# A change to a kernel

A Trainium2 kernel in raw Bass. Each change is traced through the code before it is run; then its result is given, and at the end why.

## The inputs

From the reference program:

~~~python
D_MODEL = 1024
BATCH = 1
SEQ = 256
DEPTH = 2
D_MIX = D_MODEL
HG_WIDTH = D_MIX // 2
HG_HEAD_DIM = 128
HG_HEADS = HG_WIDTH // HG_HEAD_DIM
HG_CHUNK = 64
NSA_WIDTH = D_MIX - HG_WIDTH
NSA_HEAD_DIM = 64
NSA_HEADS = NSA_WIDTH // NSA_HEAD_DIM
NSA_KV_GROUPS = 2
NSA_HPG = NSA_HEADS // NSA_KV_GROUPS
CMP_BLOCK = 32
CMP_STRIDE = 16
CMP_HIDDEN = 128
SLC_BLOCK = 64
SLC_TOPK = 16
SLC_LOCAL = 2
WINDOW = 512
Q_BLOCK = 64
N_BUCKETS = 32
MAX_DISTANCE = 128
D_FF = ((8 * D_MODEL // 3 + 255) // 256) * 256
ALPHA = (2.0 * DEPTH) ** 0.25
BETA = (8.0 * DEPTH) ** -0.25
KV_W = NSA_KV_GROUPS * NSA_HEAD_DIM
SPLIT_SIZES = (HG_WIDTH, HG_WIDTH, HG_WIDTH, HG_WIDTH, NSA_WIDTH, KV_W, KV_W, KV_W, KV_W, KV_W, KV_W, 3 * NSA_HEADS)
D_IN = sum(SPLIT_SIZES)
NEG = -1e30
BIG = 1e9
PLE_DIM = 256
Q_BLOCK_2 = 128
EPS = 1e-6
MLA_HEADS = 8
MLA_Q_RANK = 256
MLA_KV_RANK = 128
MLA_NOPE = 64
MLA_ROPE = 32
MLA_V = 64
ROPE_THETA = 10000.0
DIFF_HEADS = 4
DIFF_QK = 64
DIFF_V = 128
def setup_inputs(seed=0):
    out = dict(first_inputs(seed))
    for name, value in second_inputs(seed + 1).items():
        if name != "x":
            out[name + "_2"] = value
    return out
def setup_inputs(seed=0):
    import zlib
    import numpy as np
    out = dict(_drawn_inputs(seed))
    spreads = {}
    factors = {'hg_lb_param': 3.218,
     'hg_norm_w': 8.0,
     'cmp_pos_k': 8.0,
     'cmp_pos_v': 8.0,
     'rel_bias': 6.722,
     'g_q_lora_2': 8.0,
     'g_kv_lora_2': 7.511,
     'g_mla_q_2': 8.0,
     'g_mla_k_2': 8.0,
     'lam_q2_2': 6.424,
     'lam_k2_2': 3.379,
     'g_win_q_2': 7.715,
     'g_win_k_2': 8.0,
     'conv_b_2': 4.36,
     'g_ple_in_2': 5.563}
    for name, (base, spread) in spreads.items():
        noise = np.random.default_rng([zlib.crc32(name.encode()), seed]).standard_normal(out[name].shape)
        drawn = base * np.exp(spread * noise) if base else spread * noise
        out[name] = jnp.asarray(drawn.astype(out[name].dtype))
    for name, factor in factors.items():
        out[name] = (out[name] * factor).astype(out[name].dtype)
    return out
~~~

## The kernel

This version passes the check below. Parts that the changes do not touch are left out, as marked.

~~~python
from contextlib import ExitStack
import numpy as np
import concourse.bass as bass
from concourse import mybir
F32 = mybir.dt.float32
F32R = mybir.dt.float32r
ACT = mybir.ActivationFunctionType
ALU = mybir.AluOpType
AX = mybir.AxisListType
P = 128
S = 256
T = S // P
D = 1024
KT = D // P
FF = 2816
FT = FF // P
L = 2
HD = 4
NEG = -1e30
GELU_SCALE = -2.0 * (2.0 / np.pi) ** 0.5
ALPHA = (2.0 * L) ** 0.25
RING = 7
UNIT = 1024
NH = 8
LEVELS = [64, 32, 16, 8, 4, 2, 1]
HG_STEPS = ["cross"] + [f"level{s}" for s in LEVELS]
PAIRED = [0, 4, 1, 5, 2, 6, 3, 7]
# ... lines 28 to 62 left out
N2 = len(UNITS2)
WORK = [4, 5, 6, 7]
# ... lines 65 to 68 left out
def banks1(layer):
    out, turn = [], [0]
    def work(*names, banks=WORK):
        for name in names:
            out.append((name, banks[turn[0] % len(banks)]))
            turn[0] += 1
# ... lines 75 to 80 left out
    if layer == 0:
        work("rev")
    work("xt10", "xt11")
# ... lines 84 to 91 stand in the diff
    work("hf1")
    out.append(("hidk", 0))
    work("nq2")
# ... lines 95 to 120 left out
def banks2():
    out, turn = [], [0]
    def work(*names):
        for name in names:
            out.append((name, WORK[turn[0] % 4]))
            turn[0] += 1
# ... lines 127 to 155 left out
    work("yt00", "yt01", "yt10", "yt11", *[f"gu{i}" for i in range(FT)])
    out.extend([("down0", 0), ("down1", 2)])
# ... lines 158 to 163 stand in the diff
    def __init__(self, block, reg):
        self.block, self.reg = block, reg
        self.index = block * L + reg
class Count:
    def __init__(self, sem, per_layer, before=0):
        self.sem, self.per, self.before = sem, per_layer, before
        self.seen = [0, 0]
    def __call__(self, at, n):
# ... lines 172 to 174 left out
        return self.sem, at.reg * self.per[at.block] + (base + n)
# ... lines 176 to 178 left out
        self.use = []
# ... lines 180 to 186 left out
    def bank(self, at, name):
        return self.use[at.index][name][0]
    def value(self, at, name, plus):
        return self.use[at.index][name][1] + plus
    def full(self, at, name):
        return self.full_sem[self.bank(at, name)], self.value(at, name, 1)
    def free(self, at, name):
        return self.free_sem[self.bank(at, name)], self.value(at, name, 1)
    def read(self, at, name):
        return self.free_sem[self.bank(at, name)], self.value(at, name, 2)
    def fills(self, at, name):
        return self.full_sem[self.bank(at, name)], 1
    def frees(self, at, name):
        return self.free_sem[self.bank(at, name)], 1
PER_LAYER = dict(
    act_step=(10, 13), dve_step=(37, 89), pool_step=(0, 2),
    x_hi=(10, 20), x_ready=(8, 6), mean=(4, 0), rstd=(4, 0), y_part=(4, 0),
# ... lines 204 to 216 left out
    ple_sig=(0, 4), ple_done=(0, 4),
)
LO = [("dve", 0, 5), ("dve", 1, 5), ("pool", 0, 2), ("dve", 2, 5), ("dve", 3, 5), ("pool", 1, 2), ("dve", 4, 5)]
# ... lines 220 to 222 left out
PARAM1 = dict(lbp=(0, 8), layer=(8, 1), gnorm=(9, 1), pos=(10, 32), w2k=(42, 64), w2v=(106, 64))
N_PARAM1 = 170
# ... lines 225 to 231 stand in the diff
    n_units = [N1, N2]
    total_units = L * (N1 + N2)
    with ctx:
        top = [nc.sbuf_base + (-nc.sbuf_base) % 64]
        def sb(name, shape, dtype=F32, at=None, line=None):
            size = 4 * int(np.prod(shape[1:]))
            if line is not None:
                top[0] += (line - top[0]) % 512
            if at is None:
                at = top[0]
                top[0] += size + (-size) % 64
            assert at + size <= nc.sbuf_usable_end, (name, at + size)
            return nc.alloc_sbuf_tensor_at(name, shape, dtype, offset=at)
        def sem(name):
            return ctx.enter_context(nc.semaphore(name))
        bank = [ctx.enter_context(nc.psum_tensor(f"bank{b}", [P, 512], F32)) for b in range(8)]
# ... lines 248 to 250 left out
        W_LINE = (top[0] - 4 * RING * UNIT) % 512
        x = sb("x", [P, T, D])
        x_t_hi = sb("x_t_hi", [P, KT, S], F32R, line=W_LINE - 64)
        x_t_lo = sb("x_t_lo", [P, KT, S], F32R)
        o_base = top[0]
# ... lines 256 to 262 left out
        ones = sb("ones", [P, P])
# ... lines 264 to 268 left out
        param1 = sb("param1", [P, N_PARAM1])
        rows_at = top[0]
        rows1 = sb("rows1", [P, 2, D])
        bias = sb("bias", [P, NH, 384])
        bias_c = sb("bias_c", [P, T, NH, 16])
        one = 4 * D
# ... lines 275 to 348 left out
        cn = sb("cn", [P, T, 384], at=pt_at)
# ... lines 350 to 362 left out
        gs2 = sb("gs2", [P, 2, S], at=gl_at + one // 2)
        hs2 = sb("hs2", [P, 2, S], at=gl_at + one)
# ... lines 365 to 382 stand in the diff
        def par1(name):
            a, n = PARAM1[name]
            return param1[:, a:a + n]
# ... lines 386 to 388 left out
        ident = const("ident")
# ... lines 390 to 397 stand in the diff
        for name, per in PER_LAYER.items():
            c[name] = Count(sem(name), per, before.get(name, 0))
        unit_begun = Count(sem("unit_begun"), (N1, N2), RING)
        hi_done = Count(sem("hi_done"), (N1, N2))
        lo_dve = Count(sem("lo_dve"), (N1 // RING * 5, N2 // RING * 5), 5)
        lo_pool = Count(sem("lo_pool"), (N1 // RING * 2, N2 // RING * 2), 2)
        x_hi, x_ready = c["x_hi"], c["x_ready"]
# ... lines 405 to 411 stand in the diff
        params2_loaded = Count(sem("params2_loaded"), (0, 16), 16)
        embedding_loaded = Count(sem("embedding_loaded"), (0, 16))
        norm_rows_loaded = Count(sem("norm_rows_loaded"), (32, 0))
# ... lines 415 to 420 stand in the diff
            return x_ready(at, 0 if t else -2 if at.index <= L else -1)
# ... lines 422 to 431 left out
        def read_p(act, at, i):
            act.wait_ge(*banks.full(at, f"p{i}"))
            if i >= 2:
# ... lines 435 to 437 left out
                else:
                    act.wait_ge(*c["p_used"](at, j + 1 - j // NH))
# ... lines 440 to 475 left out
        class Step:
# ... lines 477 to 485 left out
            def end(self, name):
                assert self.n == PER_LAYER[name][self.at.block], (name, self.at.block, self.n)
        block = ctx.enter_context(nc.Block())
        @block.sync
        def _(sp):
            def stream_unit(u, i):
                return sp.dma_start(raw[:, i, :], stream[u].rearrange("a p n -> (a p) n")).then_inc(raw_full[i], 16)
            def load_x(t):
                sp.dma_start(x[:, t, :], x_in[t * P:(t + 1) * P]).then_inc(x_in_sem[t], 16)
            load_x(0)
            sp.dma_start(ident, consts_in[:, 0:P]).then_inc(ident_in_sem, 16)
            for i in range(RING):
                stream_unit(slice(i, i + 1), i)
                if i == 0:
                    sp.dma_start(onehot[:], onehot_in).then_inc(small_in, 16)
# ... lines 501 to 527 stand in the diff
                self.eng, self.part = eng, part
            def start(self, at):
                self.at, self.next = at, RING - 1 if at.index else 0
            def upto(self, end):
                for u in range(self.next, end):
                    i = u % RING
                    if self.part == "hi":
                        self.eng.wait_ge(*unit_landed(self.at, u))
                        self.eng.wait_ge(*unit_begun(self.at, u - RING + 2))
                        self.eng.activation(w_hi[:, i, :], raw[:, i, :], ACT.Copy).then_inc(hi_done.sem, 1)
                    elif LO[i][0] == self.part:
                        self.eng.wait_ge(*hi_done(self.at, u + 1))
                        self.eng.tensor_tensor(w_lo[:, i, :], raw[:, i, :], w_hi[:, i, :].bitcast(F32),
                                               ALU.subtract).then_inc(
                            (lo_pool if self.part == "pool" else lo_dve).sem, 1)
                self.next = max(self.next, end)
            def ahead(self, u):
                self.upto(u + RING)
# ... lines 546 to 549 left out
        def _(pe):
            def use_unit(at, u):
                pe.wait_ge(*lo_taken(at, u))
            def feature_major(at, u, target, hi, lo, kts, begin=True, w0=0, k0=0, rounded=None, split=None):
# ... lines 554 to 556 left out
                for n in range(0, kts, 4):
                    if rounded:
                        rounded(n // 4)
                    for k, (a, b) in enumerate(((w_hi, hi), (w_lo, hi), (w_hi, lo))):
                        if k == 2 and split:
                            split(n // 4)
                        for kt in range(n, n + 4):
                            mm = pe.matmul(target, a[:, i, w0 + kt * P:w0 + (kt + 1) * P], b[:, k0 + kt, :],
                                           start=kt + k == 0, stop=k == 2 and kt == kts - 1)
# ... lines 566 to 577 stand in the diff
                            for (target, c0, cn) in targets[t]:
                                mm = pe.matmul(target, a[:, kt0 + j, t * P:(t + 1) * P],
                                               b[:, i, j * width + c0:j * width + c0 + cn],
                                               start=first and j + k == 0,
                                               stop=last and j == kts - 1 and k == 2)
                                if not begun:
                                    mm.then_inc(unit_begun.sem, 1)
                                    begun = True
                    ends.append(mm)
                return ends
            def token_split(at, units, t, targets, hi, lo, kt0, kts, width, first, last, rounded=None, split=None):
                for n, u in enumerate(units):
                    if rounded:
                        rounded(n)
                    ends = token_major(at, u, targets, hi, lo, kt0 + n * kts, kts, width,
                                       first and n == 0, last and n == len(units) - 1, [t], (n == 0) == (t == 0),
                                       (lambda: split(n)) if split else None)
                return ends[0]
            def tile_turned(at, name, t, source, arrived):
                for h in range(2):
                    arrived(h)
                    pe.wait_ge(*banks.free(at, f"{name}{t}{h}"))
                    b = bank[banks.bank(at, f"{name}{t}{h}")]
                    for k in range(4):
                        mm = pe.transpose(b[:, k * P:(k + 1) * P], source[:, t, (4 * h + k) * P:(4 * h + k + 1) * P], ident)
                    mm.then_inc(*banks.fills(at, f"{name}{t}{h}"))
# ... lines 604 to 610 left out
            def wide(b0):
                return [[(bank[b0 + 2 * t + h][:], h * 512, 512) for h in range(2)] for t in range(T)]
            def tile_parts(at, name, t, first):
                return (lambda h: pe.wait_ge(*x_hi(at, first + 2 * t + h + 1)),
                        lambda h: pe.wait_ge(*banks.read(at, f"{name}{t}{h}")))
            def feed_forward(at, uid, hidden_hi, hidden_lo, yt_first):
                def rounded(h):
                    for t in range(T):
                        tile_parts(at, "yt", t, yt_first)[0](h)
                def split(h):
                    for t in range(T):
                        tile_parts(at, "yt", t, yt_first)[1](h)
                for i in range(FT):
# ... lines 624 to 626 left out
                    feature_major(at, uid[f"gate{i}"], b[:, 0:S], x_t_hi, x_t_lo, KT,
                                  rounded=rounded if i == 0 else None, split=split if i == 0 else None)
# ... lines 629 to 640 left out
            def last_down(at, uid, hidden_hi, hidden_lo):
                for t in range(T):
                    for n, k in enumerate(range(FT - TAIL, FT)):
                        pe.wait_ge(*c["h_hi"](at, k + 1))
                        ends = token_major(at, uid[f"down{k}"], wide(0), hidden_hi, hidden_lo, k % TAIL, 1, D, False,
                                           k == FT - 1, [t], (n == 0) == (t == 0),
                                           lambda: pe.wait_ge(*c["h_lo"](at, k + 1)))
# ... lines 648 to 668 stand in the diff
                        pe.wait_ge(*banks.free(at, name))
# ... lines 670 to 683 stand in the diff
                        pe.wait_ge(*banks.free(at, name))
# ... lines 685 to 783 left out
                def nsa_weigh(i):
                    kind, h = i // NH, PAIRED[i % NH]
# ... lines 786 to 803 left out
                def nsa_tick(k):
# ... lines 805 to 810 left out
                    if k < NH:
# ... lines 812 to 819 stand in the diff
                nsa_tick(1)
# ... lines 821 to 955 left out
            def second_block(at):
# ... lines 957 to 985 left out
                    rounded, split = tile_parts(at, "xt", t, 0)
# ... lines 987 to 1121 left out
                for i in range(24):
                    b = BRANCHES[i % 3]
                    pe.wait_ge(*banks.free(at, f"br{i}"))
                    if i < 3:
                        pe.wait_ge(*x_hi(at, 8 + 2 * i))
                    def split(n):
                        pe.wait_ge(*banks.read(at, f"ot{2 * b}"))
                        pe.wait_ge(*banks.read(at, f"ot{2 * b + 1}"))
# ... lines 1130 to 1143 left out
                for t in range(T):
                    pe.wait_ge(*banks.free(at, f"pp{t}"))
                    token_split(at, [uid["pp0"], uid["pp1"]], t, wide(0), pe_hi, pe_lo, 0, 1, D, True, True
# ... lines 1147 to 1162 stand in the diff
                second_block(Layer(1, l))
        @block.scalar
        def _(act):
            step = Step(act, c["act_step"])
            split = Splitter(act, "hi")
            def load_params(at):
                if at.index:
                    act.wait_ge(*x_ready(at, 0))
                act.dma_start(param1[:], param1_in[at.reg]).then_inc(params_loaded.sem, 16)
            def load_norm_rows(at, which):
                act.wait_ge(*(x_ready(at, 4) if which else c["no_ready"](at, 1)))
                act.dma_start(rows1[:], bass.AP(rows1_in.tensor, (2 * at.reg + which) * 2 * D, [[0, P], [D, 2], [1, D]])
                              ).then_inc(norm_rows_loaded.sem, 16)
            def load_gain(at, n):
# ... lines 1177 to 1180 left out
                elif at.reg:
# ... lines 1182 to 1193 stand in the diff
            def read_bank(at, name, target, source, func=ACT.Copy):
                act.wait_ge(*banks.full(at, name))
                act.activation(target, source(bank[banks.bank(at, name)]), func).then_inc(*banks.frees(at, name))
# ... lines 1197 to 1204 left out
            def first_block(at):
                uid = place(UNITS1)
                split.start(at)
                step.start(at)
# ... lines 1209 to 1217 stand in the diff
                def query(h):
# ... lines 1219 to 1246 left out
                act.wait_ge(setup_pool, POOL_SETUP)
# ... lines 1248 to 1253 left out
                act.wait_ge(*banks.read(at, "hi"))
# ... lines 1255 to 1257 left out
                act.activation(lbc[:, 20:28], lbc[:, 20:28], ACT.Exp).then_inc(c["lb_exp"].sem, 1)
# ... lines 1259 to 1274 stand in the diff
                act.wait_ge(*banks.full(at, "vv"))
# ... lines 1276 to 1413 left out
                round_tile(after, "xt", 0, 0)
# ... lines 1415 to 1418 left out
                round_tile(after, "xt", 1, 2)
# ... lines 1420 to 1468 left out
            def second_block(at):
# ... lines 1470 to 1601 left out
                for i in range(FT):
# ... lines 1603 to 1610 left out
                    act.activation(hs2_hi[:, i % TAIL, :], hs2[:, i % 2, :], ACT.Copy).then_inc(c["h_hi"].sem, 1)
                act.wait_ge(*c["conv_ready"](at, FT))
                act.dma_start(param2[:], param2_in[at.reg + 1]).then_inc(params2_loaded.sem, 16)
# ... lines 1614 to 1617 left out
                round_tile(at, "zt", 0, 16)
                rms_stats(at, 2, 1)
# ... lines 1620 to 1626 stand in the diff
                            act.wait_ge(*banks.full(at, f"pg{t}"))
                        if n >= 2:
                            act.wait_ge(*c["ple_done"](at, n - 1))
                        act.activation(ple[:, n % 2, :], bank[n][:], ACT.Sigmoid).then_inc(c["ple_sig"].sem, 1)
                embedding_gate(0)
                if at.reg + 1 < L:
# ... lines 1633 to 1637 left out
                    round_tile(after, "xt", 0, 0)
                    embedding_gate(1)
                    act.preload_act_table_set("natural_log_exp_and_others")
                    rms_stats(after, 0, 1)
# ... lines 1642 to 1649 stand in the diff
            for l in range(L):
                second_block(Layer(1, l))
        @block.vector
        def _(dve):
# ... lines 1654 to 1677 left out
            def rest_of_bank(at, name, hi_count, hi, target):
# ... lines 1679 to 1692 stand in the diff
                    v = x[:, t, h * 512:h * 512 + 512]
# ... lines 1694 to 1705 left out
                for h in range(2):
                    cols = slice(h * 512, h * 512 + 512)
# ... lines 1708 to 1714 left out
                for h in range(2):
                    cols = slice(h * 512, h * 512 + 512)
                    dve.scalar_tensor_tensor(x[:, t, cols], y1[:, t, cols], stat[:, 8 + t:9 + t], rows1[:, 1, cols],
                                             ALU.mult, ALU.add).then_inc(x_ready.sem, 1)
            def first_block(at):
                uid = place(UNITS1)
# ... lines 1721 to 1735 stand in the diff
                a0, a1 = par1("lbp")[:, 0:4], par1("lbp")[:, 4:8]
# ... lines 1737 to 1739 left out
                dve.tensor_tensor(lbc[:, 24:28], a1, m, ALU.subtract).then_inc(c["lb_diff"].sem, 1)
                for kv in range(2):
                    ins = dve.tensor_copy(blocks[:, kv, :, 15:16], par1("pos")[:, 16 * kv:16 * kv + 16].unsqueeze(2))
                ins.then_inc(c["blocks_ready"].sem, 1)
                split.ahead(uid["hi3"])
                dve.wait_ge(*banks.full(at, "hi"))
                for t in range(T):
                    ins = dve.tensor_copy(hv[:, t, :], bank[t][:])
                ins.then_inc(*banks.frees(at, "hi"))
                if at.index == 0:
                    dve.wait_ge(consts_in_sem, 16)
# ... lines 1751 to 1758 left out
                step(dve.tensor_scalar(lb, lb, par1("layer"), None, ALU.mult))
# ... lines 1760 to 1762 left out
                step(dve.tensor_tensor(omlz, oml, zero, ALU.subtract))
# ... lines 1764 to 1776 stand in the diff
                turn = [0]
# ... lines 1778 to 2076 left out
                    rest_of_tile(after, "xt", 1, 0)
# ... lines 2078 to 2083 left out
                    rest_of_tile(after, "xt", 1, 0)
# ... lines 2085 to 2127 left out
            def second_block(at):
# ... lines 2129 to 2372 left out
                rest_of_tile(at, "zt", 0, 16)
# ... lines 2374 to 2380 stand in the diff
                    if h:
                        dve.nop().then_inc(*banks.frees(at, f"pg{t}"))
                    v, g = x[:, t, h * 512:h * 512 + 512], ple[:, h, :]
                    step(dve.tensor_tensor(g, g, e[:, t, h * 512:h * 512 + 512], ALU.mult))
                    dve.tensor_tensor(v, v, g, ALU.add).then_inc(c["ple_done"].sem, 1)
                    if h:
                        dve.wait_ge(*c["ple_done"](at, n + 1))
                        dve.nop().then_inc(x_ready.sem, 1)
                embedding_added(0)
                embedding_added(1)
                if at.reg + 1 < L:
# ... lines 2392 to 2394 left out
                    rest_of_tile(after, "xt", 0, 0)
                    embedding_added(2)
                    embedding_added(3)
                    rms_apply(after, 0, 1)
# ... lines 2399 to 2408 stand in the diff
                second_block(Layer(1, l))
        @block.gpsimd
        def _(pool):
# ... lines 2412 to 2449 left out
            def second_block(at):
# ... lines 2451 to 2463 left out
                for t in range(T):
                    split.ahead(uid[f"gl{2 + 2 * t}"])
                    pool.wait_ge(*c["mla_rstd"](at, t + 1))
                    step(pool.tensor_tensor(qk[:, t], qk[:, t], mla_ms[:, 16 * t:16 * t + 16].unsqueeze(2)
                                            .broadcast_to([P, 16, 96]), ALU.mult))
                    split.ahead(uid[f"gl{3 + 2 * t}"])
                    v = qk[:, t].rearrange("p (a n) d -> p a n d", a=2)
# ... lines 2471 to 2477 stand in the diff
            pool.nop().then_inc(unit_begun.sem, RING)
            pool.nop().then_inc(lo_dve.sem, 5)
            pool.nop().then_inc(lo_pool.sem, 2)
            ins = [pool.memset(ones[:], 1.0), pool.memset(mean_ones[:], 1.0 / P), pool.memset(eps5[:], 1e-5),
                   pool.memset(eps6[:], 1e-6), pool.memset(blocks[:], 0.0), pool.memset(bias_c[:], NEG)]
            for i in ins:
                i.then_inc(setup_pool, 1)
            for t in range(T):
                pool.wait_ge(x_in_sem[t], 16)
                pool.nop().then_inc(x_ready.sem, 2)
# ... lines 2488 to 2494 left out
def rows(w, kts):
# ... lines 2496 to 2498 left out
    for i in range(0, k // P, kts):
        part = tiles[i:i + kts]
        part = part.transpose(1, 0, 2).reshape(P, -1)
# ... lines 2502 to 2519 left out
    parts = [np.stack([unit(name) for name in UNITS1[:UNITS1.index("first_gate0")]]),
             ffn_units(a["w_ffn_gate"][l], a["w_ffn_up"][l], a["w_ffn_down"][l], ffn_order1())]
# ... lines 2522 to 2531 left out
    parts = [rows(latents, 2), rows(dq, 2), rows(dk, 2), rows(dv, 2), rows(a["w_uq_2"][l], 1),
             rows(a["w_ukv_2"][l], 1), rows(sq[:, pair], 2), rows(skv, 2), by_tile, branch, rows(a["w_out_2"][l], 1), rows(a["w_ple_proj_2"][l], 1),
             ffn_units(a["w_ffn_gate_2"][l], a["w_ffn_up_2"][l], a["w_ffn_down_2"][l], ffn_order()), rows(a["w_ple_gate_2"][l], 1)]
# ... lines 2535 to 2546 left out
    parts = [tiles("g_q_lora_2", 2),
             tiles("g_kv_lora_2", 1), twice("g_diff_q_2"), twice("g_diff_k_2"), twice("g_win_q_2"), twice("g_win_k_2"),
             a["g_diff_out_2"][:, :, None], conv, tiles("conv_b_2", FT), everywhere(a["g_mla_q_2"]),
             everywhere(a["g_mla_k_2"]), everywhere(a["win_sink_2"]), everywhere(a["lam_q1_2"]), everywhere(a["lam_q2_2"]),
             everywhere(a["lam_k1_2"]), everywhere(a["lam_k2_2"]),
             everywhere(np.stack([lam_init, 1 - lam_init], axis=1).astype(np.float32))]
# ... lines 2553 to 2559 left out
def shape_constants():
# ... lines 2561 to 2569 left out
    onehot = np.zeros((33, 384), np.float32)
    dist = 255 - np.arange(384)
    row = np.where(dist >= 0, bucket_of(np.maximum(dist, 0)), 32)
    onehot[row, np.arange(384)] = 1.0
    return c, onehot
def kernel(**inputs):
# ... lines 2576 to 2578 left out
    consts, onehot = shape_constants()
    stream = np.concatenate([stream_first(a, l) for l in range(L)] + [stream_second(a, l) for l in range(L)]
# ... lines 2581 to 2583 left out
    param1 = np.concatenate([np.stack([lbp] * L), np.stack([np.full((P, 1), float(l), np.float32) for l in range(L)]),
                             a["hg_norm_w"].reshape(L, P, 1), cmp_pos, a["cmp_w2_k"], a["cmp_w2_v"]], axis=2)
    rows1 = np.stack([a["ln1_g"], a["ln1_b"], a["ln2_g"], a["ln2_b"]], axis=1)
    rb = np.concatenate([a["rel_bias"], np.full((1, 8), NEG, np.float32)])
    positions = a["positions_2"].reshape(S)
    pos = np.concatenate([np.broadcast_to(positions, (P, S)), positions.reshape(T, P).T], axis=1)
    theta = np.float32(10000.0) ** (-np.arange(ROPE, dtype=np.float32) / np.float32(ROPE))
    token, key = np.arange(S).reshape(T, P).T[:, :, None], np.arange(S)
    band = np.where(np.abs(key - token) <= 128, 0.0, 1e30).astype(np.float32)
# ... lines 2593 to 2599 stand in the diff
    args = []
# ... lines 2601 to 2608 left out
~~~

## The check

Each version is built for the chip and then run in the instruction-level simulator with its race detector on. The run must end, and the outputs must be finite and agree with the reference within bounds. A version can fail by a data race, a semaphore race, a deadlock, NaN or inf, wrong values, a read of memory that it has not written, or a refusal by the build. The simulator fills memory that was never written with NaN and refuses most reads of bytes that still belong to an earlier tile.

## Change 1, to the kernel above

~~~diff
--- before.py
+++ after.py
@@ -84,8 +84,6 @@
     out.append(("hi", 0))
     work("kc", "vc", "ks", "nq0")
     out.append(("vv", 2))
-    if layer == 0:
-        work(*[f"flip{n}" for n in range(6)])
     tick(0)
     work("nq1", "hf0")
     tick(1)
@@ -158,6 +156,7 @@
     work("zt00", "zt01", "zt10", "zt11")
     out.extend([("pg0", 0), ("pg1", 2)])
     return out
+PARTS = [(0, 0, 512), (0, 512, 512), (1, 0, 512), (1, 512, 256), (1, 768, 256)]
 def place(units):
     return {u: i for i, u in enumerate(units)}
 class Layer:
@@ -225,7 +224,7 @@
 PARAM2 = dict(g_lora=(0, 3), g_dq=(3, 1), g_dk=(4, 1), g_sq=(5, 1), g_sk=(6, 1), g_do=(7, 1), conv=(8, 66),
               conv_b=(74, 22), g_mla=(96, 192), sink=(288, 8), lam_q=(296, 128), lam_k=(424, 128), lam_init=(552, 2))
 N_PARAM2 = 554
-def program(nc, stream, x_in, consts_in, onehot_in, rb_in, flip_in, param1_in, rows1_in,
+def program(nc, stream, x_in, consts_in, onehot_in, rb_in, param1_in, rows1_in,
             pos_in, freq_in, band_in, param2_in, rows2_in, pe_in, out):
     ctx = ExitStack()
     base_units = [0, L * N1]
@@ -365,18 +364,16 @@
         hs2_hi = sb("hs2_hi", [P, TAIL, S], F32R, at=gl_at + 2 * one - 320)
         hs2_lo = sb("hs2_lo", [P, TAIL, S], F32R, at=gl_at + 4 * one + 192)
         ple = sb("ple", [P, 2, 512], at=gl_at + 3 * one)
-        bias_r = sb("bias_r", [P, NH, 384], at=o_base)
         onehot = sb("onehot", [33, 384], at=o_base + 3 * one)
         rb = sb("rb", [33, 8], at=o_base + 3 * one + 2048)
         rev = sb("rev", [8, 384], at=o_base + 4 * one)
-        flip = sb("flip", [P, P], at=o_base + 4 * one + 2048)
         pos_i = sb("pos_i", [P, S + T], mybir.dt.int32, at=top1)
         pos_f = sb("pos_f", [P, S + T], at=top1 + 1056)
         freq = sb("freq", [P, ROPE], at=top1 + 2112)
         angle = sb("angle", [P, T, 2, ROPE], at=top1 + 2176)
         turns = sb("turns", [P, T, 2, ROPE], at=top1 + 2432)
         hv_dram = nc.dram_tensor("hv_dram", [S, 512], F32, kind="Internal").ap()
-        rev_dram = nc.dram_tensor("rev_dram", [8, 384], F32, kind="Internal").ap()
+        rev_dram = nc.dram_tensor("rev_dram", [NH, P, 384], F32, kind="Internal").ap()
         def const(name):
             a, n = CONSTS[name]
             return consts[:, a:a + n]
@@ -390,8 +387,8 @@
         banks = Banks([sem(f"bank_full{b}") for b in range(8)], [sem(f"bank_free{b}") for b in range(8)],
                       [banks1(l) for l in range(L)] + [banks2() for l in range(L)])
         raw_full = [sem(f"raw_full{i}") for i in range(RING)]
-        ident_in_sem, consts_in_sem, small_in, flip_in_sem, rev_stored, bias_loaded, stored = [
-            sem(n) for n in ("ident_loaded", "consts_loaded", "tables_loaded", "flip_loaded", "rev_stored", "bias_loaded", "stored")]
+        ident_in_sem, consts_in_sem, small_in, rev_stored, bias_loaded, stored, pg_part = [
+            sem(n) for n in ("ident_loaded", "consts_loaded", "tables_loaded", "rev_stored", "bias_loaded", "stored", "pg_part")]
         x_in_sem = [sem(f"x_loaded{t}") for t in range(T)]
         before = dict(unit_begun=RING, x_ready=4, lo_dve=RING - 2, lo_pool=3)
         c = {}
@@ -405,7 +402,6 @@
         setup_dve, setup_pool, rms_done = sem("setup_dve"), sem("setup_pool"), sem("rms_done")
         pos_loaded, table_dve, table_act = sem("positions_loaded"), sem("table_dve"), sem("table_act")
         POOL_SETUP = 6
-        LAST_X = 4 + L * 8 + L * 6
         params_loaded = Count(sem("params_loaded"), (16, 0))
         hv_stored = Count(sem("hv_stored"), (16, 0))
         hv_loaded = [Count(sem(f"hv_loaded{i}"), (16 * (3 if i == 1 else 2), 0)) for i in range(3)]
@@ -415,6 +411,9 @@
         gain_loaded = Count(sem("gain_loaded"), (0, 64))
         def params(at):
             return params_loaded(at, 16)
+        def last_parts(at):
+            b = [bank[2], bank[3], bank[banks.bank(at, "zt00")]]
+            return [(b[n][:, 0:width], c0, width) for n, (_, c0, width) in enumerate(PARTS[2:])]
         def x_begun(at, t):
             if at.index == 0:
                 return x_ready(at, 0)
@@ -501,27 +500,35 @@
                     sp.dma_start(rb[:], rb_in).then_inc(small_in, 16)
                 elif i == 1:
                     load_x(1)
-            sp.dma_start(flip[:], flip_in).then_inc(flip_in_sem, 16)
             sp.dma_start(consts[:, P:N_CONST], consts_in[:, P:N_CONST]).then_inc(consts_in_sem, 16)
+            def unit_after(i):
+                engine, rank, per_round = LO[i]
+                sp.wait_ge((lo_pool if engine == "pool" else lo_dve).sem, per_round + rank + 1)
+                stream_unit(slice(RING + i, RING + i + 1), i)
             sp.wait_ge(setup_dve, 1)
-            sp.dma_start(rev_dram, rev[:]).then_inc(rev_stored, 16)
+            sp.dma_start(rev_dram, rev[:].unsqueeze(1).broadcast_to([NH, P, 384])).then_inc(rev_stored, 16)
+            unit_after(0)
+            unit_after(1)
             sp.wait_ge(rev_stored, 16)
-            for (c0, n, first) in ((0, P, P), (P, S, 0)):
-                sp.dma_start(bias_r[:, :, c0:c0 + n], bass.AP(rev_dram.tensor, first, [[1, P], [384, NH], [1, n]])
+            for (c0, n, first) in ((0, P, 2 * P - 1), (P, S, P - 1)):
+                sp.dma_start(bias[:, :, c0:c0 + n], bass.AP(rev_dram.tensor, first, [[383, P], [P * 384, NH], [1, n]])
                              ).then_inc(bias_loaded, 16)
+            for i in range(2, RING):
+                unit_after(i)
             sp.dma_start(param2[:], param2_in[0]).then_inc(params2_loaded.sem, 16)
             sp.dma_start(pos_i[:], pos_in).then_inc(pos_loaded, 16)
             sp.dma_start(freq[:], freq_in).then_inc(pos_loaded, 16)
             sp.dma_start(dist_w[:], band_in).then_inc(pos_loaded, 16)
-            with sp.Fori(1, (total_units + RING) // RING) as r:
+            with sp.Fori(2, total_units // RING) as r:
                 for i in range(RING):
                     engine, rank, per_round = LO[i]
                     sp.wait_ge((lo_pool if engine == "pool" else lo_dve).sem, r * per_round + (rank + 1))
                     stream_unit(bass.ds(r * RING + i, 1), i)
-            for t in range(T):
-                sp.wait_ge(x_ready.sem, LAST_X - 1 + t)
-                sp.dma_start(out[t * P:(t + 1) * P], x[:, t, :]).then_inc(stored, 16)
-            sp.wait_ge(stored, 16 * T)
+            last = Layer(1, L - 1)
+            for n, (t, c0, cn) in enumerate(PARTS):
+                sp.wait_ge(*c["ple_done"](last, n + 1))
+                sp.dma_start(out[t * P:(t + 1) * P, c0:c0 + cn], x[:, t, c0:c0 + cn]).then_inc(stored, 16)
+            sp.wait_ge(stored, 16 * len(PARTS))
             sp.wait_ge(params2_loaded.sem, 16 + 16 * L)
         class Splitter:
             def __init__(self, eng, part):
@@ -566,12 +573,18 @@
                             if begin and kt + k == 0:
                                 mm.then_inc(unit_begun.sem, 1)
                 return mm
+            def keep_busy(n):
+                for _ in range(n):
+                    pe.matmul(bank[3][:, 0:P], ones[:], ones[:], start=True, stop=True)
             def token_major(at, u, targets, hi, lo, kt0, kts, width, first, last, tiles=range(T), begins=True,
-                            split=None):
-                use_unit(at, u)
+                            split=None, late_low=False):
+                if not late_low:
+                    use_unit(at, u)
                 i, ends, begun = u % RING, [], not begins
                 for t in tiles:
                     for k, (a, b) in enumerate(((hi, w_hi), (hi, w_lo), (lo, w_hi))):
+                        if k == 1 and late_low:
+                            use_unit(at, u)
                         if k == 2 and split:
                             split()
                         for j in range(kts):
@@ -648,21 +661,37 @@
                     ends[0].then_inc(*banks.fills(at, f"down{t}"))
             def first_block(at):
                 uid = place(UNITS1)
+                def x_turned(t):
+                    tile_turned(at, "xt", t, x, lambda h: pe.wait_ge(*x_ready(at, 2 * t + h - 3)))
                 if at.index == 0:
+                    pe.wait_ge(setup_pool, 1)
+                    keep_busy(6)
                     pe.wait_ge(ident_in_sem, 16)
-                for t in range(T):
-                    tile_turned(at, "xt", t, x, lambda h: pe.wait_ge(*x_ready(at, 2 * t + h - 3)))
-                    if at.index == 0 and t == 0:
-                        pe.wait_ge(small_in, 32)
-                        pe.wait_ge(*banks.free(at, "rev"))
-                        pe.matmul(bank[banks.bank(at, "rev")][0:8, 0:384], rb[:], onehot[:], start=True, stop=True
-                                  ).then_inc(*banks.fills(at, "rev"))
-                    if t == 0:
-                        pe.wait_ge(*banks.free(at, "hi"))
-                    rounded, split = tile_parts(at, "xt", t, 0)
-                    end = token_split(at, [uid[f"hi{k}"] for k in range(4)], t,
-                                      [[(bank[tt][:], 0, 512)] for tt in range(T)], x_t_hi, x_t_lo, 0, 2, 512,
-                                      True, True, lambda n: rounded(n // 2), lambda n: split(n // 2))
+                    x_turned(0)
+                    pe.wait_ge(small_in, 32)
+                    pe.wait_ge(*banks.free(at, "rev"))
+                    pe.matmul(bank[banks.bank(at, "rev")][0:8, 0:384], rb[:], onehot[:], start=True, stop=True
+                              ).then_inc(*banks.fills(at, "rev"))
+                    keep_busy(4)
+                    pe.wait_ge(*banks.free(at, "hi"))
+                    for n, t in ((0, 0), (1, 0), (0, 1), (1, 1), (2, 0), (2, 1), (3, 0), (3, 1)):
+                        if (n, t) == (1, 0):
+                            x_turned(1)
+                        rounded, split = tile_parts(at, "xt", t, 0)
+                        rounded(n // 2)
+                        u = uid[f"hi{n}"]
+                        pe.wait_ge(*hi_done(at, u + 1))
+                        end = token_major(at, u, [[(bank[tt][:], 0, 512)] for tt in range(T)], x_t_hi, x_t_lo, 2 * n, 2,
+                                          512, n == 0, n == 3, [t], t == (n == 1), lambda: split(n // 2), late_low=True)[0]
+                else:
+                    for t in range(T):
+                        x_turned(t)
+                        if t == 0:
+                            pe.wait_ge(*banks.free(at, "hi"))
+                        rounded, split = tile_parts(at, "xt", t, 0)
+                        end = token_split(at, [uid[f"hi{k}"] for k in range(4)], t,
+                                          [[(bank[tt][:], 0, 512)] for tt in range(T)], x_t_hi, x_t_lo, 0, 2, 512,
+                                          True, True, lambda n: rounded(n // 2), lambda n: split(n // 2))
                 end.then_inc(*banks.fills(at, "hi"))
                 def projections(names):
                     for name in names:
@@ -670,14 +699,6 @@
                         feature_major(at, uid[name], bank[banks.bank(at, name)][:, 0:S], x_t_hi, x_t_lo, KT
                                       ).then_inc(*banks.fills(at, name))
                 projections(["kc", "vc", "ks", "nq0"])
-                def bias_turned():
-                    pe.wait_ge(flip_in_sem, 16)
-                    pe.wait_ge(bias_loaded, 32)
-                    flat = bias_r[:].rearrange("p h n -> p (h n)")
-                    for n in range(6):
-                        pe.wait_ge(*banks.free(at, f"flip{n}"))
-                        pe.matmul(bank[banks.bank(at, f"flip{n}")][:], flip[:], flat[:, 512 * n:512 * n + 512],
-                                  start=True, stop=True).then_inc(*banks.fills(at, f"flip{n}"))
                 def hidden(kv, half):
                     name = f"hid{'kv'[kv]}"
                     if half == 0:
@@ -812,8 +833,6 @@
                         nsa_scores(k)
                 values(0)
                 values(1)
-                if at.index == 0:
-                    bias_turned()
                 nsa_tick(0)
                 values(2)
                 projections(["nq1", "hf0"])
@@ -1147,16 +1166,29 @@
                                 ).then_inc(*banks.fills(at, f"pp{t}"))
                 y_turned("yt", 1, 4)
                 feed_forward(at, uid, hs2_hi, hs2_lo, 12)
+                gated, parts = wide(0), []
+                if at.reg + 1 == L:
+                    parts = last_parts(at)
+                    gated = [gated[0], parts]
                 for t in range(T):
                     y_turned("zt", t, 8)
                     pe.wait_ge(*banks.free(at, f"pg{t}"))
+                    if t and parts:
+                        pe.wait_ge(*banks.read(at, "zt00"))
                     rounded, split = tile_parts(at, "zt", t, 16)
-                    token_split(at, [uid[f"pg{k}"] for k in range(4)], t, wide(0), x_t_hi, x_t_lo, 0, 1, D, True, False,
+                    token_split(at, [uid[f"pg{k}"] for k in range(4)], t, gated, x_t_hi, x_t_lo, 0, 1, D, True, False,
                                 lambda n: rounded(0), lambda n: split(0))
                 for t in range(T):
                     pe.wait_ge(*banks.read(at, f"zt{t}1"))
-                    token_split(at, [uid[f"pg{k}"] for k in range(4, 8)], t, wide(0), x_t_hi, x_t_lo, 4, 1, D, False, True
-                                ).then_inc(*banks.fills(at, f"pg{t}"))
+                    if t == 0 or not parts:
+                        token_split(at, [uid[f"pg{k}"] for k in range(4, 8)], t, gated, x_t_hi, x_t_lo, 4, 1, D, False, True
+                                    ).then_inc(*banks.fills(at, f"pg{t}"))
+                    else:
+                        for part in parts:
+                            for k in range(4, 8):
+                                end = token_major(at, uid[f"pg{k}"], [[], [part]], x_t_hi, x_t_lo, k, 1, D,
+                                                  False, k == 7, [1], False)
+                            end[0].then_inc(pg_part, 1)
             for l in range(L):
                 first_block(Layer(0, l))
             for l in range(L):
@@ -1182,12 +1214,14 @@
                     act.wait_ge(*c["y_ready"](at, 0))
                 act.dma_start(gain[:], bass.AP(rows2_in.tensor, (4 * at.reg + n) * D, [[0, P], [1, D]])
                               ).then_inc(gain_loaded.sem, 16)
+            def round_half(at, name, t, h):
+                act.wait_ge(*banks.full(at, f"{name}{t}{h}"))
+                act.activation(x_t_hi[:, 4 * h:4 * h + 4, t * P:(t + 1) * P],
+                               bank[banks.bank(at, f"{name}{t}{h}")][:].rearrange("p (k s) -> p k s", s=P), ACT.Copy
+                               ).then_inc(x_hi.sem, 1)
             def round_tile(at, name, t, first):
                 for h in range(2):
-                    act.wait_ge(*banks.full(at, f"{name}{t}{h}"))
-                    act.activation(x_t_hi[:, 4 * h:4 * h + 4, t * P:(t + 1) * P],
-                                   bank[banks.bank(at, f"{name}{t}{h}")][:].rearrange("p (k s) -> p k s", s=P), ACT.Copy
-                                   ).then_inc(x_hi.sem, 1)
+                    round_half(at, name, t, h)
             def round_bank(at, name, target, n):
                 act.wait_ge(*banks.full(at, name))
                 act.activation(target, bank[banks.bank(at, name)][:, 0:n], ACT.Copy).then_inc(x_hi.sem, 1)
@@ -1209,9 +1243,11 @@
                 load_params(at)
                 if at.index == 0:
                     act.preload_act_table_set("natural_log_exp_and_others")
-                    for t, units in enumerate((1, 4)):
-                        split.upto(units)
-                        round_tile(at, "xt", t, 0)
+                    round_half(at, "xt", 0, 0)
+                    split.upto(1)
+                    round_half(at, "xt", 0, 1)
+                    split.upto(3)
+                    round_tile(at, "xt", 1, 0)
                 def projected(name, target):
                     split.ahead(uid[name])
                     read_bank(at, name, target, lambda b: b[:, 0:S])
@@ -1259,16 +1295,9 @@
                 projected("nq0", nq[:, 0, :])
                 split.ahead(uid["vv0"])
                 split.ahead(uid["vv1"])
-                if at.index == 0:
-                    flat = bias[:].rearrange("p h n -> p (h n)")
-                    for n in range(1, 6, 2):
-                        read_bank(at, f"flip{n}", flat[:, 512 * n:512 * n + 512], lambda b: b[:])
                 act.wait_ge(*c["blocks_ready"](at, 1))
                 act.wait_ge(*banks.read(at, "kc"))
                 act.wait_ge(*banks.read(at, "vc"))
-                if at.index == 0:
-                    for n in range(6):
-                        act.wait_ge(*banks.read(at, f"flip{n}"))
                 act.activation(blocks_hi, blocks[:], ACT.Copy).then_inc(c["blocks_hi"].sem, 1)
                 items(0)
                 split.ahead(uid["vv2"])
@@ -1620,7 +1649,7 @@
                 round_tile(at, "zt", 1, 18)
                 if at.reg + 1 < L:
                     load_gain(Layer(1, at.reg + 1), 0)
-                split.upto(N2 + 3)
+                split.upto(N2 + 3 if at.reg + 1 < L else N2)
                 def embedding_gate(t):
                     for n in (2 * t, 2 * t + 1):
                         if n % 2 == 0:
@@ -1642,8 +1671,12 @@
                     split.ahead(N2 - 1)
                     round_tile(after, "xt", 1, 2)
                 else:
-                    embedding_gate(1)
-                    split.ahead(N2 - 1)
+                    for n in range(2, len(PARTS)):
+                        _, c0, n_c = PARTS[n]
+                        act.wait_ge(pg_part, n - 1)
+                        act.wait_ge(*c["ple_done"](at, min(n - 1, 2)))
+                        act.activation(ple[:, c0 // 512, c0 % 512:c0 % 512 + n_c], last_parts(at)[n - 2][0], ACT.Sigmoid
+                                       ).then_inc(c["ple_sig"].sem, 1)
                 step.end("act_step")
             for l in range(L):
                 first_block(Layer(0, l))
@@ -1679,14 +1712,16 @@
                 dve.wait_ge(*x_hi(at, hi_count))
                 dve.tensor_tensor(target, bank[banks.bank(at, name)][:].rearrange("p (k s) -> p k s", s=S),
                                   hi.bitcast(F32), ALU.subtract).then_inc(*banks.frees(at, name))
+            def rest_of_half(at, name, t, h, first):
+                dve.wait_ge(*x_hi(at, first + 2 * t + h + 1))
+                tokens = slice(t * P, (t + 1) * P)
+                dve.tensor_tensor(x_t_lo[:, 4 * h:4 * h + 4, tokens],
+                                  bank[banks.bank(at, f"{name}{t}{h}")][:].rearrange("p (k s) -> p k s", s=P),
+                                  x_t_hi[:, 4 * h:4 * h + 4, tokens].bitcast(F32), ALU.subtract
+                                  ).then_inc(*banks.frees(at, f"{name}{t}{h}"))
             def rest_of_tile(at, name, t, first):
                 for h in range(2):
-                    dve.wait_ge(*x_hi(at, first + 2 * t + h + 1))
-                    tokens = slice(t * P, (t + 1) * P)
-                    dve.tensor_tensor(x_t_lo[:, 4 * h:4 * h + 4, tokens],
-                                      bank[banks.bank(at, f"{name}{t}{h}")][:].rearrange("p (k s) -> p k s", s=P),
-                                      x_t_hi[:, 4 * h:4 * h + 4, tokens].bitcast(F32), ALU.subtract
-                                      ).then_inc(*banks.frees(at, f"{name}{t}{h}"))
+                    rest_of_half(at, name, t, h, first)
             def layer_norm(at, which, sums, t, between=None, later=None):
                 dve.wait_ge(*banks.full(at, f"{sums}{t}"))
                 for h in range(2):
@@ -1721,15 +1756,16 @@
                 split.start(at)
                 step.start(at)
                 if at.index == 0:
-                    split.upto(1)
-                    rest_of_tile(at, "xt", 0, 0)
-                    split.upto(2)
                     dve.wait_ge(*banks.full(at, "rev"))
                     dve.tensor_copy(rev[:], bank[banks.bank(at, "rev")][0:8, 0:384]).then_inc(setup_dve, 1)
                     dve.wait_ge(setup_dve, 1)
                     dve.nop().then_inc(*banks.frees(at, "rev"))
+                    split.upto(1)
+                    rest_of_half(at, "xt", 0, 0, 0)
+                    split.upto(2)
+                    rest_of_half(at, "xt", 0, 1, 0)
+                    rest_of_tile(at, "xt", 1, 0)
                     split.upto(4)
-                    rest_of_tile(at, "xt", 1, 0)
                     dve.wait_ge(setup_pool, POOL_SETUP)
                 dve.wait_ge(*params(at))
                 lb, zero, oml, lbz, omlz = (lbc[:, 4 * n:4 * n + 4] for n in range(5))
@@ -1764,13 +1800,7 @@
                 dve.nop().then_inc(c["bounds"].sem, 1)
                 split.ahead(uid["vv0"])
                 if at.index == 0:
-                    flat = bias[:].rearrange("p h n -> p (h n)")
-                    for n in range(0, 6, 2):
-                        dve.wait_ge(*banks.full(at, f"flip{n}"))
-                        dve.tensor_copy(flat[:, 512 * n:512 * n + 512], bank[banks.bank(at, f"flip{n}")][:]
-                                        ).then_inc(*banks.frees(at, f"flip{n}"))
-                    for n in range(6):
-                        dve.wait_ge(*banks.read(at, f"flip{n}"))
+                    dve.wait_ge(bias_loaded, 32)
                     dve.tensor_copy(bias_c[:, 0, :, 0:7], bias[:, :, 31:P:16])
                     dve.tensor_copy(bias_c[:, 1, :, 0:15], bias[:, :, P + 31:384:16]).then_inc(setup_dve, 1)
                 split.ahead(uid["vv1"])
@@ -2374,7 +2404,7 @@
                 rms_apply(at, 2, 1)
                 rest_of_tile(at, "zt", 1, 16)
                 dve.wait_ge(*c["e_ready"](at, 1))
-                split.upto(N2 + 3)
+                split.upto(N2 + 3 if at.reg + 1 < L else N2)
                 def embedding_added(n):
                     t, h = n // 2, n % 2
                     dve.wait_ge(*c["ple_sig"](at, n + 1))
@@ -2399,10 +2429,14 @@
                     split.ahead(N2 - 1)
                     rest_of_tile(after, "xt", 1, 0)
                 else:
-                    embedding_added(2)
-                    embedding_added(3)
-                    split.ahead(N2 - 1)
-                step.end("dve_step")
+                    for n in range(2, len(PARTS)):
+                        _, c0, n_c = PARTS[n]
+                        dve.wait_ge(*c["ple_sig"](at, n + 1))
+                        v, g = x[:, 1, c0:c0 + n_c], ple[:, c0 // 512, c0 % 512:c0 % 512 + n_c]
+                        step(dve.tensor_tensor(g, g, e[:, 1, c0:c0 + n_c], ALU.mult))
+                        dve.tensor_tensor(v, v, g, ALU.add).then_inc(c["ple_done"].sem, 1)
+                if at.reg + 1 < L:
+                    step.end("dve_step")
             for l in range(L):
                 first_block(Layer(0, l))
             for l in range(L):
@@ -2471,7 +2505,7 @@
                     pool.tensor_tensor(v, v, par2("g_mla").rearrange("p (a d) -> p a d", a=2).unsqueeze(2)
                                        .broadcast_to([P, 2, 8, 96]), ALU.mult).then_inc(c["mla_scaled"].sem, 1)
                 for u in range(uid["gl6"], N2):
-                    split.ahead(u)
+                    split.upto(min(u + RING, N2 if at.reg + 1 == L else N2 + RING))
                 step.end("pool_step")
             for b in range(8):
                 pool.nop().then_inc(banks.free_sem[b], 1)
@@ -2593,7 +2627,7 @@
     pe = a["p_2"][:, 0].transpose(0, 2, 1).reshape(L, 2, P, S).transpose(0, 2, 1, 3)
     rows2 = np.stack([a["g_mix_2"], a["g_ffn_2"], a["g_ple_2"], a["g_ple_in_2"]], axis=1)
     arrays = dict(stream=stream, x_in=a["x"][0], consts=consts, onehot=onehot, rb=rb,
-                  flip=np.eye(P, dtype=np.float32)[::-1], param1=param1, rows1=rows1, positions=pos,
+                  param1=param1, rows1=rows1, positions=pos,
                   freq=np.broadcast_to(theta, (P, ROPE)), band=band, param2=params_second(a), rows2=rows2,
                   pe=pe)
     nc = bacc.Bacc("TRN2", target_bir_lowering=False, num_devices=1, dynamic_dma_scratch_size=1024)
~~~

### Trace

1. Hunks in order.
- `banks1`: six `flip` names leave layer 0's rotation.
- `PARTS`: five output pieces. `flip_in`, `bias_r` and `flip` go, and `rev_dram` becomes `[NH, P, 384]`.
- Semaphores: `flip_loaded` leaves, `pg_part` enters. `last_parts` uses banks 2, 3 and that of `zt00`.
- sync: `rev` is stored 128 times, `bias` is loaded with a skewed pattern, units 7 to 13 are peeled, and the output leaves in five parts.
- tensor: `keep_busy` in bank 3, `late_low`, a new order for `hi`, and a split last gate.
- scalar and vector: half-tile rounding, a new start order, a last gate by parts, removed flip reads.
- gpsimd: splitting is capped at `N2` in the last layer.

2. Bias contents. The old result was `bias_r` row 127-p, that is rev[first + 127 - p + i], with first = 128 for columns 0..127 and 0 for the rest. The new address is `first + 383*p + 384*P*h + i` = row p of copy h, column first - p + i. With first = 255 this is 255-p+i, which equals the old value; the range is 128..382. With first = 127 it is 127-p+i for i < 256, range 0..382. No column leaves its row of 384, and the last element is in bounds. The store repeats its source with step 0, which the DMA page permits, and every destination element is named once. The `sp.wait_ge(rev_stored, 16)` orders the DRAM read after the write.

3. Who reads `bias` first? DVE waits `bias_loaded` 32, the total of both loads, and then makes `bias_c`. The `setup_dve` increment still follows. The reads of `bias` in the items are left out.

4. Removed ACT waits on `flip` reads before `blocks_hi`. They protected at least `bias_r` and `flip` as PE sources, now gone. Could `blocks_hi` or a later tile overlay `rev` at `o_base + 4*one` while its store is still reading? The address of `blocks_hi` is in left-out lines. The PE matmul that reads `onehot` and `rb` precedes `kc` in PE order, so ACT's wait on `kc` covers those two. For `rev` this stays an open item, not a finding.

5. Does sync stall? `unit_after(0)` waits lo_dve >= 5+0+1 = 6: five seeded plus unit 0. DVE copies `rev` first, then does `upto(1)`. `unit_after(1)` wants 7, from `upto(2)`. For i=2, lo_pool >= 2+0+1 = 3. The Fori from r=2 wants r*per_round+rank+1, for unit (r-1)*7+i, the occupant of slot i. The last r is total/7-1, so unit total-1 is loaded and no padding.

6. Start, layer 0, run by hand. PE: `setup_pool` 1 is the memset of `ones`, the first in the pool list; `keep_busy` writes bank 3, which only PE touches until `vv`. It turns `xt00`, `xt01`, then `rev`. DVE frees `rev`. ACT rounds xt00, makes hi of unit 0, rounds xt01, makes 1 and 2, rounds xt10 and xt11.
- (0,0): x_hi 1, hi_done 1; `use_unit` at k=1 needs DVE's `upto(1)`; `split` needs `rest_of_half(0,0)`, which follows at once.
- (1,0): tile 1 is turned; if the left-out line gives xt00 bank 4, xt11 is bank 4 again, already freed. Unit 1 lo is `upto(2)`.
- (0,1): x_hi 3 from ACT, and `rest_of_tile(xt,1)` for the low part.
- (2,0) and (2,1): unit 2's low part is pool's, after hi_done 3.
- (3,0): hi_done 4, although ACT stops at `upto(3)`.

7. Is unit 3 ever rounded? ACT's next splitting call lies in left-out lines. The printed code constrains it: ACT waits `banks.read(at, "hi")`, given only by DVE after `split.ahead(uid["hi3"])`, that is hi_done 10. So ACT must pass `upto(10)` before that wait even in the passing version. Unit 9 needs unit 3 begun, and (3,0) needs only hi_done 4 and DVE's `upto(4)`, now after `rest_of_tile`. Nothing loops here unless ACT waits for `hi` full itself, and the bank is copied by DVE.

8. `unit_begun` in the new order: `t == (n == 1)` is true at (0,0), (1,1), (2,0), (3,0), four increments. Unit 1 is announced after (0,1), when unit 0 is finished for both tiles; units 2 and 3 likewise. Slots are not released early. The starts n==0 fall at (0,0) and (0,1) in banks 0 and 1, separate banks, so the interleave of tiles clears no open group's bits.

9. Rotation without flips. nq1 and the ticks get banks shifted by two. Each use still waits `banks.free` counted from the same table; ACT and DVE take the bank from it. The new predecessors are kc, vc, ks and nq0, which ACT reads without needing later PE work as printed. The waits that named the flips have all gone.

10. Last gate on PE. `gated` = tile 0 wide in banks 0,1; tile 1: bank 2 (512), bank 3 (256), zt00's bank (256). Columns 0, 512, 768 cover 1024. `banks.read(zt00)` shows both readers finished; zt00..zt11 are four successive WORK names, so zt00's bank is not refilled. Each target's first matmul has start, in a different bank. Units pg4..7 then accumulate per part and `stop` on k=7; `end[0]` is a matmul since the list holds one tile. While ACT reads bank 2, PE writes bank 3 or the zt bank: no collision.

11. Units pg5..7 are not announced in the last layer. Highest need: ACT's hi of u=N2-1 wants count N2-6, that is pg1 begun at tile 1. That happens after ACT's `round_tile zt 1` and DVE's `rest_of_tile`, both before `upto(N2)`. With the cap, nobody asks for more. Pool's `min(u + RING, N2)` gives the same end.

12. ACT and DVE tail. pg_part needed: 1, 2, 3 for n=2, 3, 4. `ple_done` waits: 1, 2, 2. Half 0 of `ple` is free after 1, half 1 after 2; n=3 and n=4 use disjoint 256 columns. DVE waits ple_sig 3, 4, 5. The multiply is wrapped in `step`, so the add does not read a stale g. `ple_done` ends at 5 in the last layer only, so no later base is disturbed. Sync waits 1..5, each attached to the add that finishes that piece of x; `stored` waits 80. `step.end` is skipped for the changed count; ACT's count is unchanged, since the gate has no `step`.

13. Weighing. No printed line gives a failure. The riskiest new access is the DMA straight into `bias`, closed by `dve.wait_ge(bias_loaded, 32)`. What remains open is a tile overlaying `rev`, and hidden ACT order around unit 3. The forecast is that the version passes.

Verdict before the run: it passes the check (chance of passing: 80 in 100).

### Result

The version passed the check. It also gave the right result on a Trainium2 chip.

## Why change 1 passed

A near version failed with a data race:

~~~text
PsumBankConflict: PSUM bank conflict (core 0): Activation READ(bank3) and the earlier PE WRITE(bank3) both use PSUM bank 3, partitions 0-31, and nothing orders them: the earlier instruction is PE instruction #10707 and engine Activation is only synchronized with PE instructions through #10695.
Prior Instruction I-13157 :  PE Matmult out=[dt.float32@bank3_set+256:[[512, 128], [1, 256]]] in=[dt.float32r@w_hi_50_set+6912:[[7168, 128], [1, 256]], dt.float32r@x_t_lo_54_set+1920:[[2048, 128], [1, 128]]] start_tensor_calc=False stop_tensor_calc=True tile_size=(128, 128) tile_position=(0, 0)  update:S[pg_part]++1
[cut]
~~~

From that version to this one (the hunks that bear on the fault; 4 others are left out):

~~~diff
--- before.py
+++ after.py
@@ -412,4 +412,7 @@
         def params(at):
             return params_loaded(at, 16)
+        def last_parts(at):
+            b = [bank[2], bank[3], bank[banks.bank(at, "zt00")]]
+            return [(b[n][:, 0:width], c0, width) for n, (_, c0, width) in enumerate(PARTS[2:])]
         def x_begun(at, t):
             if at.index == 0:
@@ -1166,21 +1167,26 @@
                 y_turned("yt", 1, 4)
                 feed_forward(at, uid, hs2_hi, hs2_lo, 12)
+                gated, parts = wide(0), []
+                if at.reg + 1 == L:
+                    parts = last_parts(at)
+                    gated = [gated[0], parts]
                 for t in range(T):
                     y_turned("zt", t, 8)
                     pe.wait_ge(*banks.free(at, f"pg{t}"))
+                    if t and parts:
+                        pe.wait_ge(*banks.read(at, "zt00"))
                     rounded, split = tile_parts(at, "zt", t, 16)
-                    token_split(at, [uid[f"pg{k}"] for k in range(4)], t, wide(0), x_t_hi, x_t_lo, 0, 1, D, True, False,
-                                lambda n: rounded(0), lambda n: split(0), t == 0 or at.reg + 1 < L)
+                    token_split(at, [uid[f"pg{k}"] for k in range(4)], t, gated, x_t_hi, x_t_lo, 0, 1, D, True, False,
+                                lambda n: rounded(0), lambda n: split(0))
                 for t in range(T):
                     pe.wait_ge(*banks.read(at, f"zt{t}1"))
-                    if t == 0 or at.reg + 1 < L:
-                        token_split(at, [uid[f"pg{k}"] for k in range(4, 8)], t, wide(0), x_t_hi, x_t_lo, 4, 1, D, False,
-                                    True).then_inc(*banks.fills(at, f"pg{t}"))
+                    if t == 0 or not parts:
+                        token_split(at, [uid[f"pg{k}"] for k in range(4, 8)], t, gated, x_t_hi, x_t_lo, 4, 1, D, False, True
+                                    ).then_inc(*banks.fills(at, f"pg{t}"))
                     else:
-                        for (_, c0, n_c) in PARTS[2:]:
+                        for part in parts:
                             for k in range(4, 8):
-                                end = token_major(at, uid[f"pg{k}"],
-                                                  [[], [(bank[2 + c0 // 512][:, c0 % 512:c0 % 512 + n_c], c0, n_c)]],
-                                                  x_t_hi, x_t_lo, k, 1, D, False, k == 7, [1], False, by_group=False)
+                                end = token_major(at, uid[f"pg{k}"], [[], [part]], x_t_hi, x_t_lo, k, 1, D,
+                                                  False, k == 7, [1], False)
                             end[0].then_inc(pg_part, 1)
             for l in range(L):
@@ -1670,6 +1676,5 @@
                         act.wait_ge(pg_part, n - 1)
                         act.wait_ge(*c["ple_done"](at, min(n - 1, 2)))
-                        cols = slice(c0 % 512, c0 % 512 + n_c)
-                        act.activation(ple[:, c0 // 512, cols], bank[2 + c0 // 512][:, cols], ACT.Sigmoid
+                        act.activation(ple[:, c0 // 512, c0 % 512:c0 % 512 + n_c], last_parts(at)[n - 2][0], ACT.Sigmoid
                                        ).then_inc(c["ple_sig"].sem, 1)
                 step.end("act_step")
~~~

The easiest place to break is the last gate's tile 1, where Activation starts reading one part while PE still accumulates the next. The near version kept columns 512 to 767 and 768 to 1023 both in bank 3: `bank[2 + c0 // 512][:, c0 % 512:c0 % 512 + n_c]`. `pg_part` 2 released the Activation read of the first 256 columns while PE wrote the other 256. The message shows this: PE #10707 writes `bank3_set+256` with `S[pg_part]++1`, and Activation is synchronized only through #10695. The gap of 12 equals one part's 4 units times 3 products. The columns are disjoint, but the PSUM page makes a collision a matter of bank and 32-partition quadrant, not of address, and the message applies the same rule.

Here `b = [bank[2], bank[3], bank[banks.bank(at, "zt00")]]` gives each part its own bank. PE writes the third part only after `pe.wait_ge(*banks.read(at, "zt00"))`, so both readers of `zt00` have left that bank. `zt01`, `zt10` and `zt11` take the other three `WORK` banks. Activation reads through the same `last_parts(at)[n - 2][0]`, after `act.wait_ge(pg_part, n - 1)`.

The trace in hindsight. The forecast was right. Step 10 decided it: one bank per part, the `zt00` wait, and PE never in the bank that Activation reads. Step 13 ranked the `bias` DMA as riskiest, but the near failure lay in step 10's banks. Step 7 is false in "that is hi_done 10" and "ACT must pass `upto(10)`": unit 9 has i = 2, which `LO` gives to pool, so DVE's last unit there is 8 and its highest wait is `hi_done` 9. Its conclusion on unit 3 stands. The pass settles, for the simulator, the two doubts left on unseen lines: a tile over `rev` (step 4) and Activation's order around unit 3 (step 7). Steps 6 and 9 also leaned on unseen lines. The chip run gave the right result too.

To carry over. When a PSUM result is split so that one engine reads a finished part while PE still writes the next, check that the parts lie in different banks (or quadrants), not merely in different columns, and that any borrowed bank's readers are waited for.
